# A change to a kernel

A Trainium2 kernel in Tile. Each change is traced through the code before it is run; then its result is given, and at the end why.

## The inputs

From the reference program:

~~~python
D_MODEL = 1024
BATCH = 1
SEQ = 256
DEPTH = 2
HEAD_DIM = 64
D_ATTN = D_MODEL // 2
ATTN_HEADS = D_ATTN // HEAD_DIM
Q_BLOCK = 128
D_CONV = D_MODEL // 4
CONV_K = 3
D_POOL = D_MODEL // 4
POOL_WINDOWS = (2, 4, 8, 16)
POOL_GROUPS = len(POOL_WINDOWS)
POOL_GROUP_DIM = D_POOL // POOL_GROUPS
POOL_OUT_DIM = D_MODEL // POOL_GROUPS
N_BRANCHES = 3
D_FF = -(-8 * D_MODEL // (3 * 256)) * 256
EPS = 1e-6
IN_SIZES = (D_ATTN, D_ATTN, D_ATTN, ATTN_HEADS, D_CONV, D_CONV, D_CONV, D_POOL, N_BRANCHES * D_MODEL)
D_IN = sum(IN_SIZES)
IN_SPLITS = tuple(int(v) for v in np.cumsum(IN_SIZES)[:-1])
N_MIXERS = 2
N_MLA_LAYERS = (DEPTH + 1) // 2
N_DIL_LAYERS = DEPTH // 2
MLA_HEADS = 16
MLA_NOPE = 64
MLA_ROPE = 32
MLA_QK = MLA_NOPE + MLA_ROPE
MLA_V = 64
Q_LORA = 3 * D_MODEL // 8
KV_LORA = D_MODEL // 4
MLA_IN = Q_LORA + KV_LORA + MLA_ROPE
ROPE_THETA = 10000.0
DIL_GROUPS = ((128, 1), (512, 4), (2048, 16))
N_DIL_GROUPS = len(DIL_GROUPS)
DIL_HEADS = 16
N_MOD = 6
def setup_inputs(seed=0):
    out = dict(first_inputs(seed))
    for name, value in second_inputs(seed + 1).items():
        if name != "x":
            out[name + "_2"] = value
    return out
def setup_inputs(seed=0):
    import zlib
    import numpy as np
    out = dict(_drawn_inputs(seed))
    spreads = {}
    factors = {'q_norm_g': 8.0,
     'k_norm_g': 8.0,
     'norm_ffn_g': 3.127,
     'norm_mix_2': 8.0,
     'norm_mlp_2': 2.954,
     'mla_g_qa_2': 8.0,
     'mla_w_qb_2': 3.361,
     'mla_g_kva_2': 8.0,
     'mla_g_q_2': 8.0,
     'mla_g_k_2': 8.0,
     'dil_g_q_2': 8.0,
     'dil_g_k_2': 8.0,
     'rel_bias_2': 8.0}
    for name, (base, spread) in spreads.items():
        noise = np.random.default_rng([zlib.crc32(name.encode()), seed]).standard_normal(out[name].shape)
        drawn = base * np.exp(spread * noise) if base else spread * noise
        out[name] = jnp.asarray(drawn.astype(out[name].dtype))
    for name, factor in factors.items():
        out[name] = (out[name] * factor).astype(out[name].dtype)
    return out
~~~

## The kernel

This version passes the check below. Parts that the changes do not touch are left out, as marked.

~~~python
import math
from contextlib import ExitStack, nullcontext
from itertools import chain
import numpy as np
import concourse.bass as bass
import concourse.tile as tile
from concourse import mybir
from concourse._compat import with_exitstack
from concourse.masks import make_identity
F32 = mybir.dt.float32
F32R = mybir.dt.float32r
BF16 = mybir.dt.bfloat16
I32 = mybir.dt.int32
AF = mybir.ActivationFunctionType
ALU = mybir.AluOpType
AX = mybir.AxisListType
T = 256
D = 1024
EPS = 1e-6
NEG = -1e30
BLK = 128
_EDGE = [0, 1, 2, 3, 4, 5, 6, 7, 8, 15, 27, 50, 91, 166, 305, 559]
_FAR = 1e9
# ... lines 24 to 36 left out
def token_order():
    n = np.arange(T)
    c, b, i = n // 64, (n // 16) % 4, n % 16
    return 16 * i + 4 * b + c
CHUNK = 2112
LOWP = 100
def seq_chunks(blocks):
    return [("blk", blocks[i:i + 16]) for i in range(0, len(blocks), 16)]
# ... lines 45 to 107 left out
def chunk_size(c):
    if c[0] == "blk":
        return len(c[1]) * BLK
    return c[4] * sum(n for _, n in c[5])
def pack(inputs):
    parts = []
    for c in plan():
        a = np.empty((128, chunk_size(c)), np.float32)
        if c[0] == "blk":
            for i, (name, l, r, col) in enumerate(c[1]):
                d = a[:, i * BLK:(i + 1) * BLK]
                if name == "pool":
# ... lines 120 to 135 left out
def col_layout():
    lay, n = {}, 0
    for name, cnt in (
        ("norm_mix_g", 16), ("norm_ffn_g", 16), ("conv_w", 12), ("pool_scale", 16),
        ("q_norm_g", 2), ("k_norm_g", 2), ("qk_one", 1), ("ada_b", 96), ("norm_mix", 16),
        ("norm_mlp", 16), ("g_qa", 3), ("g_kva", 2), ("mg_q", 1), ("mg_k", 1), ("dg_q", 3),
        ("dg_k", 3), ("b_hi", 1),
    ):
        lay[name] = n
        n += cnt
    return lay, n
def pack_cols(inp):
    lay, n = col_layout()
    a = np.zeros((128, n), np.float32)
    def put(name, v):
        v = np.asarray(v).reshape(-1, 128)
        a[:, lay[name]:lay[name] + v.shape[0]] = v.T
# ... lines 153 to 169 left out
    a[:, lay["b_hi"]] = np.tile(hi, 4)
    return a
_ABOVE = [17] + list(range(15)) + [16] + list(range(18, 32)) + [None]
def pack_table(rel_bias):
    a = np.zeros((2, 4, 32, 4, 48), np.float32)
    for j in range(4):
        a[0, j, :, j, :] = rel_bias
        for b, up in enumerate(_ABOVE):
            if up is not None:
                a[1, j, b, j, :] = rel_bias[up]
    return a.reshape(2, 128, 192).transpose(1, 0, 2).reshape(128, 384)
def shape_consts():
    t = np.arange(T, dtype=np.float32)
    inv = np.zeros((128, 2, T), np.float32)
    for i, (a, b) in enumerate(((2, 4), (8, 16))):
        inv[:64, i] = 1.0 / np.minimum(t + 1.0, float(a))
        inv[64:, i] = 1.0 / np.minimum(t + 1.0, float(b))
# ... lines 187 to 198 left out
def tile_net(ctx, tc, wts, ada, xin, cols_in, table_in, fb_in, c_in, pos_in, inv_in, mask_in, freq_in, out):
    nc = tc.nc
    PS = bass.MemoryType.PSUM
    const = ctx.enter_context(tc.tile_pool(name="const", bufs=1))
    xpool = ctx.enter_context(tc.tile_pool(name="xpool", bufs=10))
    hpool = ctx.enter_context(tc.tile_pool(name="hpool", bufs=8))
    big = ctx.enter_context(tc.tile_pool(name="big", bufs=32))
    rawp = ctx.enter_context(tc.tile_pool(name="rawp", bufs=4))
    splp = ctx.enter_context(tc.tile_pool(name="splp", bufs=3))
    t1p = ctx.enter_context(tc.tile_pool(name="t1p", bufs=6))
    t2p = ctx.enter_context(tc.tile_pool(name="t2p", bufs=5))
    smp = ctx.enter_context(tc.tile_pool(name="smp", bufs=14))
    accp = ctx.enter_context(tc.tile_pool(name="accp", bufs=4, space=PS))
    attp = ctx.enter_context(tc.tile_pool(name="attp", bufs=4, space=PS))
    drp = ctx.enter_context(tc.tile_pool(name="drp", bufs=1, space=bass.MemoryType.DRAM))
    cnt = [0]
    def mk(pool, shape, dt, tag, bufs=None):
        cnt[0] += 1
        kw = {} if bufs is None else {"bufs": bufs}
        return pool.tile(shape, dt, tag=tag, name=f"{tag}{cnt[0]}", **kw)
    def bt(shape=(128, 512), dt=F32):
        return mk(big, list(shape), dt, "b")
    mk(big, [128, 520], F32, "b")
    def t1(shape=(128, 256), dt=F32):
        return mk(t1p, list(shape), dt, "t1")
    def t2(shape=(128, 512), dt=F32):
        return mk(t2p, list(shape), dt, "t2")
    def sm(n=1):
        return mk(smp, [128, n], F32, "sm")
    def acc():
        return mk(accp, [128, 512], F32, "acc")
    def att():
        return mk(attp, [128, 512], F32, "att")
    def cst(shape, dt, name):
        return const.tile(list(shape), dt, tag=name, name=name)
    V, S, G, PE = nc.vector, nc.scalar, nc.gpsimd, nc.tensor
    chunks = plan()
    offs, o = [], 0
    for c in chunks:
        offs.append(o)
        o += 128 * chunk_size(c)
    raw, spl = {}, {}
    pend = []
    state = {"dma": 0, "split": 0, "cost": 0.0}
    side_dma = []
    def w_dma(ci):
        n = chunk_size(chunks[ci])
        r = mk(rawp, [128, CHUNK], F32, "raw")
        nc.sync.dma_start(out=r[:, :n], in_=wts[offs[ci]:offs[ci] + 128 * n].rearrange("(p f) -> p f", f=n))
        raw[ci] = r
    def split_piece():
        ci, a, b, last = pend.pop(0)
        if a == 0:
            spl[ci] = (mk(splp, [128, CHUNK], F32R, "whi"), mk(splp, [128, CHUNK], F32R, "wlo"))
        hi, lo = spl[ci]
        r = raw[ci]
        S.copy(out=hi[:, a:b], in_=r[:, a:b])
        V.tensor_tensor(out=lo[:, a:b], in0=r[:, a:b], in1=hi[:, a:b].bitcast(F32), op=ALU.subtract)
        if last:
            del raw[ci]
    def use(ci):
        while state["dma"] <= min(ci + 4, len(chunks) - 1):
            if state["dma"] > ci + 3 and state["dma"] - 4 in raw:
                break
            w_dma(state["dma"])
            state["dma"] += 1
        while state["split"] <= min(ci + 2, len(chunks) - 1):
            n = chunk_size(chunks[state["split"]])
            h = (n // 2 + 127) // 128 * 128 if n > 1152 or state['split'] == 1 else n
            pend.append((state["split"], 0, h, h == n))
            if h < n:
                pend.append((state["split"], h, n, True))
            state["split"] += 1
        while ci not in spl or any(p[0] == ci for p in pend):
            split_piece()
        for k in [k for k in spl if k < ci - 1]:
            del spl[k]
        return spl[ci]
    fill = {"it": None, "every": 0.0, "left": 0.0}
    def filler(it, every):
        fill.update(it=it, every=every, left=every)
    def tick(ns):
        if fill["it"] is not None:
            fill["left"] -= ns
            while fill["left"] <= 0:
                fill["left"] += fill["every"]
                next(fill["it"], None)
        state["cost"] += ns
        while state["cost"] >= 1500.0:
            state["cost"] -= 1500.0
            if pend and pend[0][0] in raw:
                split_piece()
    def mm3(o_ap, w, sl, x, start, stop, wmov=False, ns=324):
        whi, wlo = w[0][:, sl], w[1][:, sl]
        xhi, xlo = x
        if wmov:
            PE.matmul(out=o_ap, lhsT=xhi, rhs=whi, start=start, stop=False)
            PE.matmul(out=o_ap, lhsT=xhi, rhs=wlo, start=False, stop=False)
            PE.matmul(out=o_ap, lhsT=xlo, rhs=whi, start=False, stop=stop)
        else:
            PE.matmul(out=o_ap, lhsT=whi, rhs=xhi, start=start, stop=False)
            PE.matmul(out=o_ap, lhsT=whi, rhs=xlo, start=False, stop=False)
            PE.matmul(out=o_ap, lhsT=wlo, rhs=xhi, start=False, stop=stop)
        tick(ns)
    lay, ncol = col_layout()
    cols = cst([128, ncol], F32, "cols")
    def col(name, i=0):
        return cols[:, lay[name] + i:lay[name] + i + 1]
    ident = cst([128, 128], F32, "ident")
    ones = cst([128, 128], F32, "ones")
    upper = cst([128, 128], F32, "upper")
    cmask = cst([128, 256], F32, "cmask")
    fb = cst([128, 16], F32, "fb")
    cond = cst([128, 1024], F32, "cond")
    mod = cst([128, 96], F32, "mod")
    mhalf = cst([128, 16], F32, "mhalf")
    one1 = cst([128, 1], F32, "one1")
    gA = cst([128, 2], F32, "gA")
    gM = cst([128, 1], F32, "gM")
    gD = cst([128, 3], F32, "gD")
    Gc = cst([128, 32], F32, "Gc")
    rtab = cst([128, 2, 64], F32, "rtab")
    posq = cst([128, 256], F32, "posq")
    posi = cst([128, 256], I32, "posi")
    fr = cst([128, 16], F32, "fr")
    pk1 = cst([128, 64], F32, "pk1")
    tb = [cst([128, 192], BF16, f"tb{i}") for i in range(3)]
    tbo = [t_.rearrange("p (j h) -> p j h", j=4)[:, :, 0:16] for t_ in tb]
    scratch = drp.tile([4 * 6 * 64, 1024], F32, tag="scr", name="scr")
    def rsqrt_small(r, ss, n, scale):
        v = sm(n)
        V.tensor_scalar(out=v[:, :n], in0=ss, scalar1=scale, scalar2=EPS, op0=ALU.mult, op1=ALU.add)
        G.tensor_tensor(out=r, in0=v[:, :n], in1=mhalf[:, :n], op=ALU.pow)
    def low(it, offset):
        while True:
            p = tc.cur_priority
            tc.cur_priority = p + offset
            try:
                v = next(it)
            except StopIteration:
                tc.cur_priority = p
                return
            tc.cur_priority = p
            yield v
    def prio(m):
        return tc.high_priority(400) if m >= 5 else nullcontext()
    class Norm:
        def __init__(self, slow=True):
            self.s, self.slow = None, slow
        def add(self, m, xt):
            with prio(m):
                self.add_(m, xt)
        def add_(self, m, xt):
            q = t1()
            S.activation(out=q, in_=xt, func=AF.Square)
            if m == 0:
                self.s = q
            else:
                s = t1()
                (G if m < 6 and self.slow else V).tensor_tensor(out=s, in0=self.s, in1=q, op=ALU.add)
                self.s = s
        def part1(self):
            ps = att()
            for tt in range(2):
                PE.matmul(out=ps[:, 2 * tt:2 * tt + 2], lhsT=self.s[:, tt * 128:tt * 128 + 128],
                          rhs=ones[:, :2], start=True, stop=True)
            self.R = sm(2)
            rsqrt_small(self.R[:, :2], ps[:, 0:4:2], 2, 1.0 / D)
        def part2(self):
            self.ps = att()
            for tt in range(2):
                PE.matmul(out=self.ps[:, tt * 128:tt * 128 + 128], lhsT=self.R[:, tt:tt + 1].to_broadcast([128, 128]),
                          rhs=ident, start=True, stop=True)
        def col(self, tt):
            return self.R[:, tt:tt + 1]
        def rows(self, half=True):
            keep = mk(const_rb, [128, 256], F32, "rb")
            S.copy(out=keep, in_=self.ps[:, :256])
            hf = None
            if half:
                hf = mk(const_rb, [128, 256], F32, "rh")
                S.activation(out=hf, in_=self.ps[:, :256], func=AF.Copy, scale=0.5)
            return keep, hf
    const_rb = ctx.enter_context(tc.tile_pool(name="const_rb", bufs=1))
    def split_scaled(dst, src, gcol, keep=None):
        S.activation(out=dst[:, 0, :], in_=src, func=AF.Copy, scale=gcol)
        V.scalar_tensor_tensor(out=dst[:, 1, :], in0=src, scalar=gcol, in1=dst[:, 0, :].bitcast(F32),
                               op0=ALU.mult, op1=ALU.subtract)
    def split_plain(dst, src):
        S.copy(out=dst[:, 0, :], in_=src)
        V.tensor_tensor(out=dst[:, 1, :], in0=src, in1=dst[:, 0, :].bitcast(F32), op=ALU.subtract)
    def parts(tl, sl=slice(None)):
        return tl[:, 0, sl], tl[:, 1, sl]
    def htile():
        return mk(hpool, [128, 2, 256], F32R, "h")
    def run(main, side=None, ratio=0.5, delay=0.0):
        b = -delay * ratio
        for c in main:
            if side is None:
                continue
            b += c * ratio
            while side is not None and b > 0:
                try:
                    b -= next(side)
                except StopIteration:
                    side = None
        return side
    def drain(side):
        if side is not None:
            for _ in side:
                pass
    xp = [bt([128, 2, 256]) for _ in range(4)]
    x = [xp[m // 2][:, m % 2, :] for m in range(8)]
    nc.scalar.dma_start(out=cols, in_=cols_in)
    G.memset(ones, 1.0)
    warm = sm(1)
    S.activation(out=warm[:, :1], in_=ones[:, :1], func=AF.Exp)
    wps = att()
    for _ in range(12):
        PE.matmul(out=wps[:, :128], lhsT=ones, rhs=ones, start=True, stop=True)
    raw[0] = mk(rawp, [128, CHUNK], F32, "raw")
    w0 = wts[0:128 * 1056].rearrange("(p f) -> p f", f=1056)
    for m in range(4):
        nc.sync.dma_start(out=xp[m], in_=xin[m * 256:m * 256 + 256, :].rearrange("(t p) n -> p t n", p=128))
        for a in {0: (0, 264), 1: (528, 792)}.get(m, ()):
            nc.sync.dma_start(out=raw[0][:, a:a + 264], in_=w0[:, a:a + 264])
    for k_ in range(1, 4):
        w_dma(k_)
    state["dma"] = 4
    make_identity(nc, ident)
    G.memset(one1, 1.0)
    G.memset(mhalf, -0.5)
    G.memset(upper, 1.0)
    G.affine_select(out=upper, in_=upper, pattern=[[1, 128]], compare_op=ALU.is_ge, fill=0.0, base=0, channel_multiplier=-1)
    G.memset(cmask, 0.0)
    G.affine_select(out=cmask, in_=cmask, pattern=[[-1, 256]], compare_op=ALU.is_ge, fill=NEG, base=128, channel_multiplier=1)
    for k_ in range(4):
        pend.append((0, 264 * k_, 264 * k_ + 264, k_ == 3))
    state["split"] = 1
    nrm = Norm(False)
    h = []
    for m in range(8):
        if m < 4:
            split_piece()
            if m == 3:
                use(0)
        ht = htile()
        split_scaled(ht, x[m], col("norm_mix_g", m))
        h.append(ht)
    for _ in range(2):
        split_piece()
    for m in range(8):
        nrm.add(m, x[m])
    nc.sync.dma_start(out=fb, in_=fb_in.partition_broadcast(128))
    nc.sync.dma_start(out=cond, in_=c_in.partition_broadcast(128))
    nc.sync.dma_start(out=posi, in_=pos_in.rearrange("(a n) -> a n", a=1).partition_broadcast(128))
    nc.sync.dma_start(out=fr, in_=freq_in.partition_broadcast(128))
    V.tensor_tensor(out=gA, in0=cols[:, lay["q_norm_g"]:lay["q_norm_g"] + 2], in1=cols[:, lay["k_norm_g"]:lay["k_norm_g"] + 2], op=ALU.mult)
    V.tensor_scalar(out=gA, in0=gA, scalar1=col("qk_one"), scalar2=None, op0=ALU.mult)
    V.tensor_scalar(out=gM, in0=col("mg_q"), scalar1=col("mg_k"), scalar2=float(96 ** -0.5), op0=ALU.mult, op1=ALU.mult)
    V.tensor_tensor(out=gD, in0=cols[:, lay["dg_q"]:lay["dg_q"] + 3], in1=cols[:, lay["dg_k"]:lay["dg_k"] + 3], op=ALU.mult)
    V.tensor_scalar(out=gD, in0=gD, scalar1=0.125, scalar2=None, op0=ALU.mult)
    def setup_b():
        th = t2([128, 512])
        for a in (0, 512):
            S.activation(out=th, in_=cond[:, a:a + 512], func=AF.Tanh, scale=0.5)
            V.tensor_scalar(out=th, in0=th, scalar1=0.5, scalar2=0.5, op0=ALU.mult, op1=ALU.add)
            V.tensor_tensor(out=cond[:, a:a + 512], in0=cond[:, a:a + 512], in1=th, op=ALU.mult)
            yield 0
        V.tensor_copy(out=posq, in_=posi)
        pf = mk(smp, [128, 2], F32, "smi", 1)
        for a in range(2):
            own = t1([128, 128])
            V.tensor_tensor_reduce(out=own, in0=posq[:, 128 * a:128 * a + 128], in1=ident, scale=1.0, scalar=0.0,
                                   op0=ALU.mult, op1=ALU.add, accum_out=pf[:, a:a + 1])
        for j in range(4):
            V.tensor_copy(out=pk1[32 * j:32 * j + 32, :], in_=posq[32 * j:32 * j + 32, :].rearrange("p (k j) -> p j k", j=4)[:, j, :])
        V.tensor_scalar(out=pk1, in0=pk1, scalar1=col("b_hi"), scalar2=None, op0=ALU.subtract)
        yield 0
        two_pi = 2.0 * math.pi
        c1 = float(np.float32(6.28125))
        c2 = float(np.float32(two_pi - 6.28125))
        c3 = float(np.float32(two_pi - c1 - c2))
        magic = 12582912.0
        for tt in range(2):
            for which in range(2):
                an = mk(smp, [128, 16], F32, "sma", 2)
                n_ = mk(smp, [128, 16], F32, "smn", 2)
                V.tensor_scalar(out=an, in0=fr, scalar1=pf[:, tt:tt + 1], scalar2=None, op0=ALU.mult)
                sh = 0.25 if which == 0 else 0.0
                V.tensor_scalar(out=n_, in0=an, scalar1=1.0 / two_pi, scalar2=sh, op0=ALU.mult, op1=ALU.add)
                V.tensor_scalar(out=n_, in0=n_, scalar1=magic, scalar2=None, op0=ALU.add)
                V.tensor_scalar(out=n_, in0=n_, scalar1=magic, scalar2=None, op0=ALU.subtract)
                for cc in (c1, c2, c3):
                    V.scalar_tensor_tensor(out=an, in0=n_, scalar=-cc, in1=an, op0=ALU.mult, op1=ALU.add)
                if which == 0:
                    V.tensor_scalar(out=an, in0=an, scalar1=math.pi / 2, scalar2=None, op0=ALU.add)
                V.tensor_scalar(out=an, in0=an, scalar1=3.1415925, scalar2=-3.1415925, op0=ALU.min, op1=ALU.max)
                S.activation(out=rtab[:, tt, 32 * which + 16:32 * which + 32], in_=an, func=AF.Sin)
            V.tensor_copy(out=rtab[:, tt, 0:16], in_=rtab[:, tt, 16:32])
            V.tensor_scalar(out=rtab[:, tt, 32:48], in0=rtab[:, tt, 48:64], scalar1=-1.0, scalar2=None, op0=ALU.mult)
            yield 0
        ta = t2([128, 2, 192])
        nc.gpsimd.dma_start(out=ta, in_=table_in.rearrange("p (a n) -> p a n", a=2))
        tf = t1([128, 192])
        V.tensor_tensor(out=tf, in0=ta[:, 0, :], in1=ta[:, 1, :], op=ALU.subtract)
        for i in range(3):
            V.tensor_copy(out=tb[i], in_=tf)
# ... lines 507 to 510 left out
    def ada_units(i):
        for n0 in range(0, 48, 2):
            w = mk(rawp, [128, CHUNK], F32, "raw")
            nc.sync.dma_start(out=w[:, :2048].rearrange("p (n k) -> p n k", n=2),
                              in_=ada[i, n0:n0 + 2].rearrange("n p k -> p n k"))
            for e in range(2):
                n = 48 * i + n0 + e
                junk = mk(t2p, [128, 1024], BF16, "t2")
                V.tensor_tensor_reduce(out=junk, in0=w[:, e * 1024:e * 1024 + 1024], in1=cond, scale=1.0, scalar=col("ada_b", n),
                                       op0=ALU.mult, op1=ALU.add, accum_out=mod[:, n:n + 1])
                modc[0] += 1
                yield 0
    def ada_finish(i, s):
        assert modc[0] >= 48 * i + 24 * s + 16
        nm = lay["norm_mix" if s == 0 else "norm_mlp"] + 8 * i
        o_ = 16 * i + 8 * s
        V.scalar_tensor_tensor(out=Gc[:, o_:o_ + 8], in0=mod[:, 48 * i + 24 * s + 8:48 * i + 24 * s + 16], scalar=1.0,
                               in1=cols[:, nm:nm + 8], op0=ALU.add, op1=ALU.mult)
    def softmax_tail(src, spans, nm, P, qs=None, act=False):
        rs = sm(len(spans))
        for i, (a, b) in enumerate(spans):
            S.activation(out=P[:, a:b], in_=src[:, a:b], func=AF.Exp, bias=nm[:, i:i + 1], scale=1.0 if qs is None else qs[i],
                         accum_out=rs[:, i:i + 1])
        rc = sm(len(spans))
        V.reciprocal(out=rc[:, :len(spans)], in_=rs[:, :len(spans)])
        for i, (a, b) in enumerate(spans):
            if act:
                S.activation(out=P[:, a:b], in_=P[:, a:b], func=AF.Copy, scale=rc[:, i:i + 1])
            else:
                V.tensor_scalar(out=P[:, a:b], in0=P[:, a:b], scalar1=rc[:, i:i + 1], scalar2=None, op0=ALU.mult)
    def attn_std(heads, qkT, vcol, oT, causal, qscale=None, done=set()):
        P, PT, O = {}, {}, {}
        D1, D2 = (3, 6) if causal else (1, 4)
        def st0(h_):
# ... lines 545 to 548 left out
            if causal:
                PE.matmul(out=ps[:, :128], lhsT=qk[:, 0, :128], rhs=qk[:, 1, :128], start=True, stop=True)
                PE.matmul(out=ps[:, 128:384], lhsT=qk[:, 0, 128:], rhs=qk[:, 1, :], start=True, stop=True)
                spans = [(0, 128), (128, 384)]
                sc = t2()
                mx = sm(2)
                for i, (a, b) in enumerate(spans):
                    V.tensor_tensor_reduce(out=sc[:, a:b], in0=ps[:, a:b], in1=cmask[:, 256 - (b - a):], scale=1.0,
                                           scalar=-3e38, op0=ALU.add, op1=ALU.max, accum_out=mx[:, i:i + 1])
                V.tensor_scalar(out=nm[:, :2], in0=mx[:, :2], scalar1=-1.0, scalar2=None, op0=ALU.mult)
                src = sc
            else:
                for i in range(2):
                    PE.matmul(out=ps[:, 256 * i:256 * i + 256], lhsT=qk[:, 0, 128 * i:128 * i + 128], rhs=qk[:, 1, :], start=True, stop=True)
                spans = [(0, 256), (256, 512)]
                mx = sm(2)
                V.tensor_reduce(out=mx[:, :2], in_=ps.rearrange("p (a b) -> p a b", a=2), axis=AX.X, op=ALU.max, negate=True)
                V.tensor_tensor(out=nm[:, :2], in0=mx[:, :2], in1=qscale(h_), op=ALU.mult)
                src = ps
# ... lines 568 to 585 left out
        def st2(h0):
            ps = acc()
            for kt in range(2):
                for e in range(2):
                    pt = PT[h0 + e]
                    o_ = ps[64 * e:64 * e + 64, :256]
                    if kt == 0:
                        PE.matmul(out=o_, lhsT=vcol(h0 + e, 0), rhs=pt[:, 0:256], start=True, stop=False)
                    elif causal:
                        PE.matmul(out=o_[:, 128:256], lhsT=vcol(h0 + e, 1), rhs=pt[:, 256:384], start=False, stop=True)
                    else:
                        PE.matmul(out=o_, lhsT=vcol(h0 + e, 1), rhs=pt[:, 256:512], start=False, stop=True)
            split_plain(oT[h0 // 2], ps[:, :256])
            done.add(h0 // 2)
            del PT[h0], PT[h0 + 1]
        n = len(heads)
        for i in range(n + D2):
# ... lines 603 to 605 left out
            if D1 <= i < n + D1:
                st1(heads[i - D1])
                yield 400
            if i >= D2 and (i - D2) % 2 == 0 and i - D2 < n:
                st2(heads[i - D2])
                yield 500
    def bias_units():
        for kb in range(2):
# ... lines 614 to 617 left out
            for half in range(2):
                st = {(r, e): bt([128, 8, 64]) for r in range(4) for e in range(2)}
                po = att()
                def onehot(kg):
                    oh = mk(t1p, [128, 256], BF16, "oh", 4)
                    V.tensor_scalar(out=oh, in0=posq, scalar1=pk1[:, kg:kg + 1], scalar2=None, op0=ALU.is_ge)
                    return oh
# ... lines 625 to 628 left out
                for g in range(0, 16, 2):
# ... lines 630 to 633 left out
                    if g == 8:
                        po = att()
                    for e, oh in enumerate(two):
                        for i in range(3):
                            PE.matmul(out=po[:, ((g + e) % 8) * 64:((g + e) % 8) * 64 + 64], lhsT=oh[:, (1 - kb) * 128:(1 - kb) * 128 + 128], rhs=tbo[i], start=i == 0, stop=i == 2)
                    for e, oh in enumerate(two):
                        for i in range(3):
                            PE.matmul(out=pw[:, e * 192:e * 192 + 192], lhsT=oh[:, kb * 128:kb * 128 + 128], rhs=tb[i], start=i == 0, stop=i == 2)
# ... lines 642 to 656 left out
                for r in range(4):
                    qt = 1 - kb if r == 3 else kb
                    for ch in range(2):
                        if r in (1, 2) and ch != half:
                            continue
                        seg = 2 * kb + half if r in (0, 3) else 3 + r
# ... lines 663 to 667 left out
    def nextc():
        ci[0] += 1
        return ci[0] - 1
    class Blocks:
        def __init__(self):
            self.base = ci[0]
            self.i = 0
        def at(self, i):
            return use(self.base + i // 16), slice((i % 16) * BLK, (i % 16 + 1) * BLK)
        def end(self, n):
            ci[0] = self.base + (n + 15) // 16
    def f1(bl, i0, xs, o_ap):
        for k, xt in enumerate(xs):
            w, sl = bl.at(i0 + k)
            mm3(o_ap, w, sl, xt, k == 0, k == len(xs) - 1)
    for l in range(2):
        vt = [bt(), bt()]
        zf = mk(smp, [128, 16], F32, "zf", 1)
        for part_ in range(2):
            n = 264 if part_ == 0 else 256
            a2 = [acc(), acc()]
            for k in range(8):
                if k == 0 or (k == 4 and part_ == 0):
                    w = use(nextc())
                kk = k % 4 if part_ == 0 else k
                for tt in range(2):
                    mm3(a2[tt][:, :n], w, slice(kk * n, kk * n + n), parts(h[k], slice(tt * 128, tt * 128 + 128)),
                        k == 0, k == 7, wmov=True, ns=330)
                if part_ == (1 if l == 0 else 0) and k == (6 if l == 0 else 5):
                    nrm.part1()
            if part_ == 0:
                held = a2
            for pp, aa in ([(0, held)] if part_ == 0 and l == 1 else [(1, a2)] if l == 1 else [] if part_ == 0 else [(0, held), (1, a2)]):
                for tt in range(2):
                    S.activation(out=vt[tt][:, 256 * pp:256 * pp + 256], in_=aa[tt][:, :256], func=AF.Copy, scale=nrm.col(tt))
# ... lines 703 to 705 left out
            if part_ == (1 if l == 0 else 0):
                nrm.part2()
                RB, _ = nrm.rows(False)
# ... lines 709 to 721 left out
        for which in range(2):
            a2 = [acc(), acc()]
            for half in range(2):
                w = use(nextc())
                for kk in range(4):
                    k = 4 * half + kk
                    for tt in range(2):
                        mm3(a2[tt], w, slice(kk * 512, kk * 512 + 512), parts(h[k], slice(tt * 128, tt * 128 + 128)),
                            k == 0, k == 7, wmov=True, ns=648)
            for tt in range(2):
                ps = a2[tt]
# ... lines 733 to 736 left out
                r = sm(8)
                rsqrt_small(r[:, :8], ss[:, :8], 8, 1.0 / 64)
                r2 = sm(8)
                V.tensor_scalar(out=r2[:, :8], in0=r[:, :8], scalar1=nrm.col(tt), scalar2=None, op0=ALU.mult)
# ... lines 741 to 749 left out
        def attn_side(qa=qa, vt=vt, e2=e2, oT=oT, l=l):
            ps = att()
            PE.matmul(out=ps[:, 0:8], lhsT=upper, rhs=e2[:, 0:8], start=True, stop=True)
            PE.matmul(out=ps[:, 8:16], lhsT=ones, rhs=e2[:, 0:8], start=True, stop=False)
            PE.matmul(out=ps[:, 8:16], lhsT=upper, rhs=e2[:, 8:16], start=False, stop=True)
            for tt in range(2):
                for hf in range(2):
# ... lines 757 to 762 left out
            for hd in range(8):
# ... lines 764 to 769 left out
                yield 720
            yield from attn_std(list(range(8)), lambda hd: qkT[hd], lambda hd, kt: vt[kt][:, hd * 64:hd * 64 + 64], oT, True)
        mg = {}
        def main_a(l=l, mg=mg):
# ... lines 774 to 810 left out
            for e in range(2):
# ... lines 812 to 819 left out
                wins = (1, 2) if e == 0 else (1, 2, 4, 8)
                for wi, wd in enumerate(wins):
                    nx = bt([128, 272])
                    last = wi == len(wins) - 1
                    if last:
                        V.tensor_copy(out=nx[0:64, 16:272], in_=cur[0:64, 16:272])
                        V.tensor_tensor(out=nx[64:128, 16:272], in0=cur[64:128, 16:272], in1=cur[64:128, 16 - wd:272 - wd], op=ALU.add)
# ... lines 827 to 922 left out
        def upd(m, a):
            with prio(m):
                upd_(m, a)
        def upd_(m, a, l=l, x=x, nx=nx, h=h, nrm=nrm):
            xt = mk(xpool, [128, 256], F32, "x")
            V.tensor_tensor(out=xt, in0=a[:, :256], in1=x[m], op=ALU.add)
            ht = htile()
            split_scaled(ht, xt, col("norm_ffn_g", 8 * l + m))
            nrm.add(m, xt)
            nx.append(xt)
            h.append(ht)
# ... lines 934 to 938 left out
        for j in range(22):
            a2 = [acc(), acc()]
            for k in range(8):
                for e in range(2):
                    w, sl = bl.at(j * 16 + e * 8 + k)
                    mm3(a2[e][:, :256], w, sl, hp_[k], k == 0, k == 7)
                if j == 0 and k == 4:
                    nrm.part1()
            if j == 0:
# ... lines 948 to 961 left out
        bl.end(352)
        nrm = Norm(False)
        nx, h = [], []
        permute = l == 1
        def upd2(m, a):
            with prio(m):
                upd2_(m, a)
# ... lines 969 to 987 left out
    def keep_warm(n):
        if n == 0:
            return
        ps = att()
        for _ in range(n):
            tc.keep_in_program_order(PE.matmul(out=ps[:, :128], lhsT=ones, rhs=ones, start=True, stop=True))
    def ada_h(i, s):
        with prio(9):
            keep_warm((4, 7)[i])
            nrm.part1()
            keep_warm((2, 2)[i])
            nrm.part2()
            keep_warm((5, 6)[i])
        hs = []
        RB = nrm.ps[:, :256]
        for m in range(8):
            t_ = t1()
            V.scalar_tensor_tensor(out=t_, in0=x[m], scalar=Gc[:, 16 * i + 8 * s + m:16 * i + 8 * s + m + 1], in1=RB, op0=ALU.mult, op1=ALU.mult)
            sc = mod[:, 48 * i + 24 * s + m:48 * i + 24 * s + m + 1]
            ht = htile()
            S.activation(out=ht[:, 0, :], in_=t_, func=AF.Identity, bias=sc)
            V.scalar_tensor_tensor(out=ht[:, 1, :], in0=t_, scalar=sc, in1=ht[:, 0, :].bitcast(F32), op0=ALU.add, op1=ALU.subtract)
            hs.append(ht)
        return hs
    def gated_update(i, s, nx, nrm, final=False, hs=None):
        def upd(m, a):
            with prio(m):
                upd_(m, a)
        def upd_(m, a):
            xt = mk(xpool, [128, 256], F32, "x")
            gc = mod[:, 48 * i + 24 * s + 16 + m:48 * i + 24 * s + 17 + m]
            assert modc[0] >= 48 * i + 24 * s + 17 + m
            V.scalar_tensor_tensor(out=xt, in0=a[:, :256], scalar=gc, in1=x[m], op0=ALU.mult, op1=ALU.add)
            nx.append(xt)
            if final:
                nc.sync.dma_start(out=out[m * 128:m * 128 + 128, :], in_=xt)
            else:
                if hs is not None:
                    ht = mk(hpool, [128, 2, 264], F32R, "h")
                    o_ = 16 * i + 8 + m
                    split_scaled(ht[:, :, :256], xt, Gc[:, o_:o_ + 1])
                    sc = mod[:, 48 * i + 24 + m:48 * i + 25 + m]
                    S.copy(out=ht[:, 0, 256:258], in_=sc.to_broadcast([128, 2]))
                    V.tensor_tensor(out=ht[:, 1, 256:258], in0=sc.to_broadcast([128, 2]), in1=ht[:, 0, 256:258].bitcast(F32), op=ALU.subtract)
                    hs.append(ht)
                nrm.add(m, xt)
        return upd
    def mlp(i, h, tasks=None):
        bl = Blocks()
        hp_ = [parts(t, slice(0, 258)) for t in h]
        mid = []
        def fin(a):
            sh = sm(1)
            S.copy(out=sh, in_=a[:, 256:257])
            r = t1()
            V.tensor_tensor(out=r, in0=a[:, :256], in1=RB, op=ALU.mult)
            S.activation(out=r, in_=r, func=AF.Relu, bias=sh)
            S.activation(out=r, in_=r, func=AF.Square)
            y = bt([128, 2, 256], F32R)
            split_plain(y, r)
            mid.append(y)
        held = []
        for j in range(0, 32, 2):
            a2 = [acc(), acc()]
            for k in range(8):
                for e in range(2):
                    w, sl = bl.at((j + e) * 8 + k)
                    mm3(a2[e][:, :258], w, sl, hp_[k], k == 0, k == 7, ns=327)
                if j == 0 and k == 7:
                    nrm.part1()
                if j == 2 and k == 1:
                    nrm.part2()
                    RB, _ = nrm.rows(False)
                    fin(held[0])
                    fin(held[1])
            if tasks is not None and j >= 4:
                next(tasks, None)
            if j == 0:
                held = a2
            else:
                for e in range(2):
                    fin(a2[e])
        mp = [parts(t) for t in mid]
        final = i == 1
        nrm2 = Norm()
        nx = []
        upd = gated_update(i, 1, nx, nrm2, final)
        for m in range(8):
            a = acc()
            f1(bl, 256 + m * 32, mp, a[:, :256])
            upd(m, a)
            if tasks is not None:
                for _ in range(2):
                    next(tasks, None)
        bl.end(512)
        return nx, nrm2
    def rope_to(dst, src, tt, tmp, nh):
        cc = rtab[:, tt, 0:32].unsqueeze(1).to_broadcast([128, nh, 32])
        s1 = rtab[:, tt, 32:48].unsqueeze(1).to_broadcast([128, nh, 16])
        s2 = rtab[:, tt, 48:64].unsqueeze(1).to_broadcast([128, nh, 16])
        V.tensor_tensor(out=dst, in0=src, in1=cc, op=ALU.mult)
        V.tensor_tensor(out=tmp[:, :, 0:16], in0=src[:, :, 16:32], in1=s1, op=ALU.mult)
        V.tensor_tensor(out=tmp[:, :, 16:32], in0=src[:, :, 0:16], in1=s2, op=ALU.mult)
        V.tensor_tensor(out=dst, in0=dst, in1=tmp, op=ALU.add)
    drain(bias)
    h = ada_h(0, 0)
    def lat_proj(n, mid_=None):
        a2 = [acc(), acc()]
        for half in range(2):
            w = use(nextc())
            for kk in range(4):
                k = 4 * half + kk
                for tt in range(2):
                    mm3(a2[tt][:, :n], w, slice(kk * n, kk * n + n), parts(h[k], slice(tt * 128, tt * 128 + 128)), k == 0, k == 7, wmov=True, ns=400)
                if mid_ is not None and k == 5:
                    mid_()
        return a2
    def latent(a2, n, gname):
        res = [bt([128, 2, 256], F32R) for _ in range(n // 128)]
        lns = []
        for tt in range(2):
            ps = a2[tt]
            j_ = t2()
            ss = sm(1)
            S.activation(out=j_[:, :n], in_=ps[:, :n], func=AF.Square, accum_out=ss[:, :1])
            r = sm(1)
            rsqrt_small(r[:, :1], ss[:, :1], 1, 1.0 / n)
            ln = t2()
            V.tensor_scalar(out=ln[:, :n], in0=ps[:, :n], scalar1=r[:, :1], scalar2=None, op0=ALU.mult)
            lns.append(ln)
        yield
        for tt in range(2):
            pt = att()
            for f in range(n // 128):
                PE.transpose(pt[:, f * 128:f * 128 + 128], lns[tt][:, f * 128:f * 128 + 128], ident)
            for f in range(n // 128):
                split_scaled(res[f][:, :, tt * 128:tt * 128 + 128], pt[:, f * 128:f * 128 + 128], col(gname, f))
        while True:
            yield res
    a_kv = lat_proj(288)
    kvT = latent(a_kv, 256, "g_kva")
    next(kvT)
    kr, skr = [], mk(smp, [128, 2], F32, "skr", 1)
    for tt in range(2):
        k_ = mk(smp, [128, 1, 32], F32, "kr", 2)
        tmp = mk(smp, [128, 1, 32], F32, "krt", 2)
        src = a_kv[tt][:, 256:288].unsqueeze(1)
        rope_to(k_, src, tt, tmp, 1)
        S.activation(out=tmp, in_=src, func=AF.Square, accum_out=skr[:, tt:tt + 1])
        kr.append(k_)
    a_q = lat_proj(384, lambda: next(kvT))
    kvT = next(kvT)
    qlT = latent(a_q, 384, "g_qa")
    next(qlT)
    oT, done = [bt([128, 2, 256], F32R) for _ in range(8)], set()
    vM, qkM, rM, postM, qaM = {}, {}, {}, {}, {}
    def proj_kv(g):
        w = use(nextc())
        akv = [acc(), acc()]
        for k in range(2):
            for tt in range(2):
                mm3(akv[tt], w, slice(k * 512, k * 512 + 512), parts(kvT[k], slice(tt * 128, tt * 128 + 128)), k == 0, k == 1, wmov=True, ns=648)
        vt = bt([128, 2, 256])
        vM[g] = vt
        ss = sm(8)
        for tt in range(2):
            sq = t1()
# ... lines 1155 to 1158 left out
        r = sm(8)
        rsqrt_small(r[:, :8], ss[:, :8], 8, 1.0 / 96)
        for tt in range(2):
            S.copy(out=vt[:, tt, :], in_=akv[tt][:, 256:512])
        postM[g, 1] = (akv, r)
    def post_kv(g):
        akv, r = postM.pop((g, 1))
        for tt in range(2):
            rk = r[:, 4 * tt:4 * tt + 4].unsqueeze(2)
            ka = bt([128, 4, 96])
            V.tensor_tensor(out=ka[:, :, 0:64], in0=akv[tt][:, :256].rearrange("p (a b) -> p a b", a=4), in1=rk.to_broadcast([128, 4, 64]), op=ALU.mult)
            V.tensor_tensor(out=ka[:, :, 64:96], in0=kr[tt].to_broadcast([128, 4, 32]), in1=rk.to_broadcast([128, 4, 32]), op=ALU.mult)
            qaM[g, 1, tt] = ka
    def proj_q(g):
        w = use(nextc())
        aq = [acc(), acc()]
        for k in range(3):
            for tt in range(2):
                mm3(aq[tt][:, :384], w, slice(k * 384, k * 384 + 384), parts(qlT[k], slice(tt * 128, tt * 128 + 128)), k == 0, k == 2, wmov=True, ns=490)
        ss = sm(8)
        for tt in range(2):
# ... lines 1180 to 1187 left out
        r = mk(smp, [128, 8], F32, "rq", 3)
        rsqrt_small(r, ss[:, :8], 8, 1.0 / 96)
        rM[g] = r
    def tr_qk(hd):
        g = hd // 4
        ps = att()
        for wh in range(2):
            for tt in range(2):
                PE.transpose(ps[:96, wh * 256 + tt * 128:wh * 256 + tt * 128 + 128], qaM[g, wh, tt][:, hd % 4, :], ident)
        t_ = bt([96, 2, 256])
        S.copy(out=t_[:, 0, :], in_=ps[:96, :256])
        S.activation(out=t_[:, 1, :], in_=ps[:96, 256:], func=AF.Copy, scale=gM[:96])
        qkM[hd] = t_
    def out_proj8(bl, xs, update, acs=None):
        if acs is None:
            acs = [acc(), acc()]
            k0 = 0
# ... lines 1205 to 1218 left out
    def out_ahead(bl, xs, n, k1, step, done):
        acs = []
        for m0 in range(0, n, step):
            ms_ = range(m0, min(m0 + step, n))
            acs += [acc() for _ in ms_]
            for k in range(k1):
                while k not in done:
                    yield None
                for m in ms_:
                    w, sl = bl.at(m * 8 + k)
                    mm3(acs[m][:, :256], w, sl, xs[k], k == 0, False)
                    yield None
        yield acs
# ... lines 1232 to 1241 left out
    for g in range(4):
# ... lines 1243 to 1248 left out
        todo += [(8 * g + n_, f) for n_, f in ops]
    at = attn_std(list(range(16)), lambda hd: qkM.pop(hd), lambda hd, kt: vM[hd // 4][:, kt, (hd % 4) * 64:(hd % 4) * 64 + 64], oT, False,
                  lambda hd: rM[hd // 4].rearrange("p (t a) -> p a t", t=2)[:, hd % 4, :], done)
    ahead, ahead_done = None, []
    for n_, _ in enumerate(at):
        while todo and todo[0][0] <= n_:
            todo.pop(0)[1]()
        if n_ in (20, 30):
            next(ada0, None)
        if n_ >= 23:
            if ahead is None:
                bl = Blocks()
                ahead = out_ahead(bl, [parts(t) for t in oT], 3, 7, 3, done)
            if not ahead_done:
                v_ = next(ahead)
                if v_ is not None:
                    ahead_done.append(v_)
    while not ahead_done:
        v_ = next(ahead)
        if v_ is not None:
            ahead_done.append(v_)
    ada_finish(0, 1)
# ... lines 1271 to 1280 left out
    def dil_proj(hp, store):
        for g in range(3):
            a2 = [acc(), acc()]
            for half in range(2):
                w = use(nextc())
                for kk in range(4):
                    k = 4 * half + kk
                    for tt in range(2):
                        mm3(a2[tt][:, :384], w, slice(kk * 384, kk * 384 + 384), parts(h[k], slice(tt * 128, tt * 128 + 128)),
                            k == 0, k == 7, wmov=True, ns=490)
                    yield 980
            qT = bt([128, 4, 2, 64])
# ... lines 1293 to 1297 left out
            for tt in range(2):
# ... lines 1299 to 1303 left out
                r = sm(4)
                rsqrt_small(r[:, :4], ss[:, :4], 4, 1.0 / 64)
                if g == 0:
                    S.copy(out=kv[:, 1, tt * 128:tt * 128 + 128], in_=ps[:, 256:384])
# ... lines 1308 to 1322 left out
    def dil_tr(store, g):
        qT, kT = store[g]
        for tt in range(2):
            qk = store.pop(("tr", g, tt))
            ps = att()
            PE.transpose(ps[:, 0:128], qk[:, 0:128], ident)
            PE.transpose(ps[:, 128:256], qk[:, 128:256], ident)
            sl = slice(tt * 128, tt * 128 + 128)
            S.copy(out=qT[0:64, 2 * tt:2 * tt + 2, 0, :], in_=ps[0:64, 0:128].rearrange("p (c q) -> p c q", c=2))
            S.copy(out=qT[64:128, 2 * tt:2 * tt + 2, 1, :], in_=ps[64:128, 0:128].rearrange("p (c q) -> p c q", c=2))
            S.activation(out=kT[:, sl], in_=ps[:, 128:256], func=AF.Copy, scale=gD[:, g:g + 1])
    def dil_attn(hp, store):
# ... lines 1335 to 1341 left out
        P, PT = {}, {}
        def st0(c):
            ps = att()
            sl = slice(c * 64, c * 64 + 64)
            for g in range(3):
                qT, kT = store[g]
                if g == 0:
                    PE.matmul(out=ps[:, 0:256], lhsT=qT[:, c].rearrange("p e q -> p (e q)"), rhs=kT, start=True, stop=True)
                else:
                    PE.matmul(out=ps[:, 192 + 64 * g:256 + 64 * g], lhsT=qT[:, c].rearrange("p e q -> p (e q)"), rhs=kT[:, sl], start=True, stop=True)
            p, mx, nm, sc = t2(), sm(1), sm(1), t2()
            V.tensor_tensor_reduce(out=sc[:, :384], in0=ps[:, :384], in1=bias_t[c].rearrange("p s k -> p (s k)"), scale=1.0, scalar=-3e38,
# ... lines 1354 to 1357 left out
        def st1(c):
            p = P.pop(c)
            ps = att()
            for j in range(3):
                PE.transpose(ps[:, j * 128:j * 128 + 128], p[:, j * 128:j * 128 + 128], ident)
            if c % 2 == 0:
                PT[c // 2] = t2([128, 2, 2, 2, 64]), t1([128, 2, 128])
            pa, pb = PT[c // 2]
            S.copy(out=pa[:, :, :, c % 2, :], in_=ps[:, :256].rearrange("p (j e q) -> p j e q", j=2, e=2))
            S.copy(out=pb[:, c % 2, :], in_=ps[:, 256:384])
        obs = []
        def st2(c2):
# ... lines 1370 to 1374 left out
            for j in range(2):
                for e in range(2):
                    PE.matmul(out=ob[64 * e:64 * e + 64, c2 * 128:c2 * 128 + 128], lhsT=kv[:, 1, j * 128 + 64 * e:j * 128 + 64 * e + 64],
                              rhs=pa[:, j, e].rearrange("p c q -> p (c q)"), start=j == 0, stop=False)
            for c in (2 * c2, 2 * c2 + 1):
                for e in range(2):
                    PE.matmul(out=ob[64 * e:64 * e + 64, c * 64:c * 64 + 64], lhsT=vc[:, c, 64 * e:64 * e + 64],
                              rhs=pb[:, c % 2, 64 * e:64 * e + 64], start=False, stop=c % 2 == 1)
        for step in ((0, 0), (0, 1), (0, 2), (1, 0), (0, 3), (1, 1), (1, 2), (2, 0), (1, 3), (2, 1)):
            (st0, st1, st2)[step[0]](step[1])
# ... lines 1385 to 1389 left out
    SIDE = (4, 5, 6, 8, 9, 10, 12, 15, 16, 18, 20)
    for hp in range(8):
        store = {"todo": []}
        for n_, c in enumerate(dil_proj(hp, store)):
            if store["todo"] and n_ in (13, 21):
                dil_tr(store, store["todo"].pop(0))
            if n_ in (2, 10, 19):
                next(ada1, None)
            if prev is not None and n_ in SIDE:
                next(prev, None)
        if prev is not None:
            drain(prev)
        def tail(store=store, hp=hp):
            while store["todo"]:
                dil_tr(store, store["todo"].pop(0))
                yield 400
            yield from dil_attn(hp, store)
# ... lines 1407 to 1412 left out
    for _ in prev:
        for _ in range(2):
            acs = acs or next(ahead)
    while acs is None:
        acs = next(ahead)
    drain(ada1)
# ... lines 1419 to 1424 left out
def kernel(**inputs):
# ... lines 1426 to 1443 left out
    }
    nc = _bacc.Bacc("TRN2", target_bir_lowering=False, num_devices=1)
    args = [nc.dram_tensor(f"in_{n}_dram", a.shape, mybir.dt.from_np(a.dtype), kind="ExternalInput").ap() for n, a in arrays.items()]
    args.append(nc.dram_tensor("out_0_dram", (D, T), F32, kind="ExternalOutput").ap())
    with _tile.TileContext(nc) as tc:
        if True:
            tile_net(tc, *args)
    r = _run(nc, [{f"in_{n}_dram": a for n, a in arrays.items()}], core_ids=[0])
# ... lines 1452 to 1456 left out
~~~

## The check

Each version is built for the chip and then run in the instruction-level simulator with its race detector on. The run must end, and the outputs must be finite and agree with the reference within bounds. A version can fail by a data race, a semaphore race, a deadlock, NaN or inf, wrong values, a read of memory that it has not written, or a refusal by the build. The simulator fills memory that was never written with NaN and refuses most reads of bytes that still belong to an earlier tile. Tile gives a tile its slot at its first write; tiles of one tag take their slots in the order in which the code first writes them, while other ready work may be reordered; a deadlock over slots is found when the kernel is built.

## Change 1, to the kernel above

~~~diff
--- before.py
+++ after.py
@@ -306,6 +306,8 @@
         return cols[:, lay[name] + i:lay[name] + i + 1]
     ident = cst([128, 128], F32, "ident")
     ones = cst([128, 128], F32, "ones")
+    ones_d = cst([128, 2], F32, "ones_d")
+    eps_d = cst([128, 4], F32, "eps_d")
     upper = cst([128, 128], F32, "upper")
     cmask = cst([128, 256], F32, "cmask")
     fb = cst([128, 16], F32, "fb")
@@ -353,17 +355,21 @@
             S.activation(out=q, in_=xt, func=AF.Square)
             if m == 0:
                 self.s = q
+            elif m == 7:
+                self.last = q
             else:
                 s = t1()
                 (G if m < 6 and self.slow else V).tensor_tensor(out=s, in0=self.s, in1=q, op=ALU.add)
                 self.s = s
         def part1(self):
             ps = att()
-            for tt in range(2):
-                PE.matmul(out=ps[:, 2 * tt:2 * tt + 2], lhsT=self.s[:, tt * 128:tt * 128 + 128],
-                          rhs=ones[:, :2], start=True, stop=True)
+            PE.matmul(out=ps[:, 0:4], lhsT=ones, rhs=eps_d, start=True, stop=False)
+            for s in (self.s, self.last):
+                for tt in range(2):
+                    PE.matmul(out=ps[:, 2 * tt:2 * tt + 2], lhsT=s[:, tt * 128:tt * 128 + 128],
+                              rhs=ones_d, start=False, stop=s is self.last and tt == 1)
             self.R = sm(2)
-            rsqrt_small(self.R[:, :2], ps[:, 0:4:2], 2, 1.0 / D)
+            G.tensor_tensor(out=self.R[:, :2], in0=ps[:, 0:4:2], in1=mhalf[:, :2], op=ALU.pow)
         def part2(self):
             self.ps = att()
             for tt in range(2):
@@ -428,6 +434,8 @@
     make_identity(nc, ident)
     G.memset(one1, 1.0)
     G.memset(mhalf, -0.5)
+    G.memset(ones_d, 1.0 / D)
+    G.memset(eps_d, EPS / 128)
     G.memset(upper, 1.0)
     G.affine_select(out=upper, in_=upper, pattern=[[1, 128]], compare_op=ALU.is_ge, fill=0.0, base=0, channel_multiplier=-1)
     G.memset(cmask, 0.0)
~~~

### Trace

1. The hunks in order.
   - Hunk 1 adds two constants to pool `const` (bufs=1, each under its own tag): `ones_d` [128, 2] F32 and `eps_d` [128, 4] F32.
   - Hunk 2, in `Norm.add_`: for m == 7 the square `q` (tag "t1") is kept as `self.last` instead of being added into a new `t1()` tile.
   - Hunk 2, in `part1`: a bank of tag "att" receives five matmuls in one group on columns 0:4 in place of two single matmuls. `rsqrt_small` is replaced by one `G.tensor_tensor` with `in0=ps[:, 0:4:2]`.
   - Hunk 3 adds two memsets on GpSimd, for `ones_d` and `eps_d`.

2. New constants: who writes them before the first read? `G.memset(ones_d, 1.0 / D)` and `G.memset(eps_d, EPS / 128)` cover the whole tiles. They stand after `G.memset(mhalf, -0.5)`, before `nrm = Norm(False)` and so before any `part1`. The tags `"ones_d"` and `"eps_d"` differ from every other `cst` name shown. The growth is 8 + 16 bytes per partition before padding, so at most a small padded amount for two tiles. The first reads are the matmuls in `part1`, which come later in program order, and Tile tracks the read after write. The memsets close this.

3. `add_` by hand.
   - m = 0: `self.s = q`.
   - m = 1: `s = self.s + q`, and `self.s = s`.
   - m = 3 (middle): the same.
   - m = 6: the condition `m < 6 and self.slow` is false, so VectorE adds and `self.s` holds squares 0 to 6.
   - m = 7: `self.last = q`, with no add.

   Is square 7 lost? `part1` loops over `(self.s, self.last)`, so both reach the sum. Is `self.last` set whenever `part1` runs? Each `Norm` shown is fed m = 0 to 7: the first by `for m in range(8): nrm.add(m, x[m])`, and `mlp` by `for m in range(8)` with `upd(m, a)`. Some callers, such as `upd2_` and `out_proj8`, are partly left out. The old m == 7 branch also needed all eight squares, so nothing printed contradicts an m = 7 call.

4. Slots of tag "t1", bufs=6. Formerly one sum tile lived until `part1`. Now two tiles live: the m = 6 sum and the m = 7 square. One allocation per norm is saved, because the m = 7 sum is gone. Could the extra held slot give a deadlock? The readers of both tiles are the `part1` matmuls, which need only `ones_d`, `ones`, `eps_d` and an "att" bank. Between add 7 and `part1`, `mlp` allocates no t1 before `if j == 0 and k == 7: nrm.part1()`, since its `fin` calls come afterwards. In `ada_h`, `part1` precedes the `t1()` loop. Four slots remain elsewhere. No cycle is found on printed lines.

5. The accumulation group.
   - Matmul 1: `out=ps[:, 0:4], lhsT=ones, rhs=eps_d, start=True`. K = 128, M = 128, N = 4. Each element is 128 × EPS/128 = EPS. By the Trainium skill's PSUM page, the start flag clears the bits over the bank in the written quadrants and then sets them on the written columns, here 0 to 3.
   - Matmul 2: s = `self.s`, tt = 0, columns 0:2, `start=False`, bits set, so it adds the partial sum/D.
   - Matmul 3: tt = 1, columns 2:4, adds.
   - Matmul 4: s = `self.last`, tt = 0, columns 0:2, adds, stop False.
   - Matmul 5: tt = 1, stop True.

   Does columns 0:2 having no stop of its own matter? The stop flag has no observable effect in hardware by the same page, and matmul 1's group spans all four columns and ends with matmul 5. Is the middle start missing for columns 2:4? Matmul 1 wrote them. The shapes agree: `rhs=ones_d` is [128, 2], and `lhsT` is [128, 128].

6. The value. Column 0 ends as EPS + sum/D for tokens 0 to 127, and column 2 the same for tokens 128 to 255. The old path computed `ss * (1.0 / D) + EPS` and then raised it to -0.5. The strided pick `0:4:2` still takes columns 0 and 2. Arithmetically the two agree up to rounding, so no wrong value follows from the sum.

7. The final instruction: `G.tensor_tensor(out=self.R[:, :2], in0=ps[:, 0:4:2], in1=mhalf[:, :2], op=ALU.pow)`. Which memory and engine are these? `V, S, G, PE = nc.vector, nc.scalar, nc.gpsimd, nc.tensor`, so `G` is fixed to GpSimd and not left for Tile to pick. `ps = att()` is `mk(attp, [128, 512], F32, "att")`, and `attp` is opened with `space=PS`, i.e. PSUM. `in0` is therefore a PSUM operand of a GpSimd instruction. In the old `rsqrt_small`, PSUM was read only by `V.tensor_scalar(out=v[:, :n], in0=ss, ...)`, and the GpSimd pow then read `v`, an SBUF tile of `smp`. The change removes that hop.

8. Is a GpSimd read of PSUM permitted in some form? The Trainium skill's PSUM page states that GpSimd has no PSUM read or write ports and that any such instruction with a PSUM operand fails the back end's verifier with "GPSIMD Instructions cannot access PSUM". The size (two elements per partition) and the F32 dtype give no exemption. Tile's routing away from GpSimd concerns only engine-agnostic ops, and this one names its engine. So the instruction is illegal wherever it is built.

9. Is the line reached? `nrm.part1()` is called unconditionally in the l = 0 pass at `part_ == 1` and `k == 6`, while the instructions are being created. The Python loops are unrolled at build, so the illegal operand is emitted in every build. The other GpSimd calls in the hunks stay in SBUF: `ones_d`, `eps_d` and `mhalf` are all `const` tiles.

10. Remaining place: `rsqrt_small` keeps its other callers with `ss` from `sm(...)` tiles. `part2` reads `self.R` as before, and `self.R` is fully written, so nothing further arises.

11. Weighing. The sum, the start flags, the slots and the constants close by the lines quoted. The one fault is the PSUM operand of a GpSimd `tensor_tensor` in `part1`. It does not depend on the schedule and is met at the first `part1`, before any simulated execution. The forecast is that the build refuses the kernel over this operand.

Verdict before the run: the build refuses it (chance of passing: 3 in 100).

### Result

The version was refused by the build.

~~~text
ValueError: I-374 (InstTensorTensor): ins[0], tensor 'att54_367', is in PSUM, which the Pool engine (nc.gpsimd) cannot read or write, and the compiler refuses it. Issue this instruction on nc.vector or nc.scalar, or give it a tensor in SBUF
  line 1458, in kernel: tile_net(tc, *args)
  line 705, in tile_net: nrm.part1()
  line 372, in part1: G.tensor_tensor(out=self.R[:, :2], in0=ps[:, 0:4:2], in1=mhalf[:, :2], op=ALU.pow)
~~~

## Why change 1 failed

Another version passed the same check. Against the failing version:

~~~diff
--- before.py
+++ after.py
@@ -306,8 +306,6 @@
         return cols[:, lay[name] + i:lay[name] + i + 1]
     ident = cst([128, 128], F32, "ident")
     ones = cst([128, 128], F32, "ones")
-    ones_d = cst([128, 2], F32, "ones_d")
-    eps_d = cst([128, 4], F32, "eps_d")
     upper = cst([128, 128], F32, "upper")
     cmask = cst([128, 256], F32, "cmask")
     fb = cst([128, 16], F32, "fb")
@@ -363,13 +361,12 @@
                 self.s = s
         def part1(self):
             ps = att()
-            PE.matmul(out=ps[:, 0:4], lhsT=ones, rhs=eps_d, start=True, stop=False)
-            for s in (self.s, self.last):
+            for i, s in enumerate((self.s, self.last)):
                 for tt in range(2):
                     PE.matmul(out=ps[:, 2 * tt:2 * tt + 2], lhsT=s[:, tt * 128:tt * 128 + 128],
-                              rhs=ones_d, start=False, stop=s is self.last and tt == 1)
+                              rhs=ones[:, :2], start=i == 0 and tt == 0, stop=i == 1 and tt == 1)
             self.R = sm(2)
-            G.tensor_tensor(out=self.R[:, :2], in0=ps[:, 0:4:2], in1=mhalf[:, :2], op=ALU.pow)
+            rsqrt_small(self.R[:, :2], ps[:, 0:4:2], 2, 1.0 / D)
         def part2(self):
             self.ps = att()
             for tt in range(2):
@@ -434,8 +431,6 @@
     make_identity(nc, ident)
     G.memset(one1, 1.0)
     G.memset(mhalf, -0.5)
-    G.memset(ones_d, 1.0 / D)
-    G.memset(eps_d, EPS / 128)
     G.memset(upper, 1.0)
     G.affine_select(out=upper, in_=upper, pattern=[[1, 128]], compare_op=ALU.is_ge, fill=0.0, base=0, channel_multiplier=-1)
     G.memset(cmask, 0.0)
@@ -1068,7 +1063,7 @@
                     RB, _ = nrm.rows(False)
                     fin(held[0])
                     fin(held[1])
-            if tasks is not None and j >= 4:
+            if tasks is not None and j >= 2:
                 next(tasks, None)
             if j == 0:
                 held = a2
@@ -1084,7 +1079,7 @@
             a = acc()
             f1(bl, 256 + m * 32, mp, a[:, :256])
             upd(m, a)
-            if tasks is not None:
+            if tasks is not None and m < 6:
                 for _ in range(2):
                     next(tasks, None)
         bl.end(512)
~~~

The changed `part1` ends with `G.tensor_tensor(out=self.R[:, :2], in0=ps[:, 0:4:2], in1=mhalf[:, :2], op=ALU.pow)`. `G` is `nc.gpsimd`, and `ps = att()` comes from `attp`, opened with `space=PS`, so `in0` lies in PSUM. The message names that operand, `ins[0]`, tensor `'att54_367'` of instruction I-374, and the traceback runs through `nrm.part1()` to this line.

The rule that decides the case is that GpSimd cannot access PSUM. It stands in the message and, independently, in the Trainium skill's PSUM page. The call is made while the instructions are being created, so the refusal depends on no schedule.

Before the change the same sums passed through `rsqrt_small`. There `V.tensor_scalar(out=v[:, :n], in0=ss, ...)` read PSUM on VectorE and wrote the SBUF tile `v`, and only then did the GpSimd `pow` read `v`. The change folded the scale and EPS into the matmuls and so dropped that hop.

The repair's line `rsqrt_small(self.R[:, :2], ps[:, 0:4:2], 2, 1.0 / D)` restores the hop, which cures the fault. Removing `eps_d` and `ones_d` follows from it: `rsqrt_small` applies the scale and EPS again, so the matmuls return to `ones[:, :2]`.

On a chip. The build refuses this version, so no program exists and nothing reaches a chip.

The trace in hindsight. The forecast was right. Step 7 decided it, by following `G` to `nc.gpsimd` and `ps` to the PSUM pool; step 8 supplied the rule and step 9 showed that the call is always reached.

One sentence of step 3 is too wide: in `mlp` with i == 1, `final` is true and `upd_` sends `xt` out without calling `nrm.add`, so that `Norm` is not fed m = 0 to 7. This does not touch the verdict. Recounted: 128 × EPS/128 is EPS, `0:4:2` picks columns 0 and 2, and the two constants hold 8 and 16 bytes per partition.

The refusal settles only the operand. The five-matmul group, the values and the "t1" slots of the refused version were not run. The passing version keeps `self.last` and a single group with one start; there the first matmul covers columns 0:2 only. Steps 3 and 4 rested in part on left-out callers.

To carry over. When a change removes an intermediate step between a PSUM tile and a GpSimd instruction, trace every operand of that instruction to the pool it comes from. GpSimd cannot read PSUM, so the removed VectorE step may have been the needed move to SBUF.
